# A change to a kernel

A Trainium2 kernel in Tile. Each change is traced through the code before it is run; then its result is given, and at the end why.

## The inputs

From the reference program:

~~~python
D_MODEL = 1024
BATCH = 1
SEQ = 2048
DEPTH = 1
CTX_LEN = 256
GRID_W = 64
EPS = 1e-6
MIX_WIDTH = D_MODEL
GLA_WIDTH = MIX_WIDTH // 2
DIFF_WIDTH = MIX_WIDTH - GLA_WIDTH
GLA_HEADS = 4
GLA_DV = GLA_WIDTH // GLA_HEADS
GLA_DK = GLA_DV // 2
GLA_QK = GLA_HEADS * GLA_DK
GLA_GATE_RANK = 16
GLA_GATE_NORM = 16.0
GLA_CHUNK = 64
DIFF_HEADS = 4
DIFF_DV = DIFF_WIDTH // DIFF_HEADS
DIFF_DH = DIFF_DV // 2
ROPE_BASE = 10000.0
ROPE_AXIS_DIM = DIFF_DH // 2
Q_BLOCK = 128
FFN_HIDDEN = ((8 * D_MODEL // 3 + 255) // 256) * 256
IN_SIZES = (GLA_QK, GLA_QK, GLA_WIDTH, GLA_WIDTH, 2 * GLA_GATE_RANK, DIFF_WIDTH, DIFF_WIDTH, DIFF_WIDTH)
W_IN_COLS = sum(IN_SIZES)
kernel_name = "hymba_gla_diffattn_dit_block"
_drawn_inputs = setup_inputs
def setup_inputs(seed: int = 0) -> dict:
    key = jax.random.key(seed)
    ks = jax.random.split(key, 20)
    f32 = jnp.float32
    nrm = lambda k, shape, s: jax.random.normal(k, shape, f32) * s
    return {
        "x": nrm(ks[0], (BATCH, SEQ, D_MODEL), 1.0),
        "c": nrm(ks[1], (BATCH, D_MODEL), 1.0),
        "ctx": nrm(ks[2], (BATCH, CTX_LEN, D_MODEL), 1.0),
        "c_ctx": nrm(ks[3], (D_MODEL,), 1.0),
        "w_mod": nrm(ks[4], (DEPTH, D_MODEL, 6 * D_MODEL), 0.5 * D_MODEL ** -0.5),
        "b_mod": nrm(ks[5], (DEPTH, 6 * D_MODEL), 0.01),
        "norm1_g": 1.0 + nrm(ks[6], (DEPTH, D_MODEL), 0.02),
        "w_in": nrm(ks[7], (DEPTH, D_MODEL, W_IN_COLS), D_MODEL ** -0.5),
        "gla_gate_up": nrm(ks[8], (DEPTH, 2, GLA_GATE_RANK, GLA_QK), GLA_GATE_RANK ** -0.5),
        "gla_gate_bias": nrm(ks[9], (DEPTH, 2, GLA_QK), 0.1),
        "gla_norm_g": 1.0 + nrm(ks[10], (DEPTH, GLA_DV), 0.02),
        "diff_q_norm_g": 1.0 + nrm(ks[11], (DEPTH, DIFF_DH), 0.02),
        "diff_k_norm_g": 1.0 + nrm(ks[12], (DEPTH, DIFF_DH), 0.02),
        "diff_lambda_q": nrm(ks[13], (DEPTH, 2, DIFF_DH), 0.1),
        "diff_lambda_k": nrm(ks[14], (DEPTH, 2, DIFF_DH), 0.1),
        "diff_norm_g": 1.0 + nrm(ks[15], (DEPTH, DIFF_DV), 0.02),
        "w_out": nrm(ks[16], (DEPTH, MIX_WIDTH, D_MODEL), MIX_WIDTH ** -0.5),
        "norm2_g": 1.0 + nrm(ks[17], (DEPTH, D_MODEL), 0.02),
        "w_ffn_in": nrm(ks[18], (DEPTH, D_MODEL, 2 * FFN_HIDDEN), D_MODEL ** -0.5),
        "w_ffn_out": nrm(ks[19], (DEPTH, FFN_HIDDEN, D_MODEL), FFN_HIDDEN ** -0.5),
    }
def setup_inputs(seed=0):
    import zlib
    import numpy as np
    out = dict(_drawn_inputs(seed))
    spreads = {}
    factors = {'ctx': 4.672,
     'b_mod': 4.206,
     'norm1_g': 8.0,
     'gla_gate_bias': 8.0,
     'gla_norm_g': 8.0,
     'diff_q_norm_g': 8.0,
     'diff_k_norm_g': 8.0,
     'diff_lambda_q': 8.0,
     'diff_lambda_k': 8.0,
     'diff_norm_g': 8.0,
     'norm2_g': 8.0}
    for name, (base, spread) in spreads.items():
        noise = np.random.default_rng([zlib.crc32(name.encode()), seed]).standard_normal(out[name].shape)
        drawn = base * np.exp(spread * noise) if base else spread * noise
        out[name] = __import__('jax').numpy.asarray(drawn.astype(out[name].dtype))
    for name, factor in factors.items():
        out[name] = (out[name] * factor).astype(out[name].dtype)
    return out
~~~

## The kernel

This version passes the check below. Parts that the changes do not touch are left out, as marked.

~~~python
import math
from contextlib import ExitStack
import numpy as np
import concourse.bass as bass
import concourse.tile as tile
from concourse import mybir
from concourse.masks import make_identity
from concourse._compat import with_exitstack
F32 = mybir.dt.float32
F32R = mybir.dt.float32r
AF = mybir.ActivationFunctionType
ALU = mybir.AluOpType
AX = mybir.AxisListType
PSUM = bass.MemoryType.PSUM
DRAM = bass.MemoryType.DRAM
P = 128
D = 1024
KT = 8
SEQ = 2048
CTX = 256
NK = SEQ + CTX
NG = NK // 256
NT = SEQ // P
HID = 2816
NH = HID // P
EPS = 1e-6
LAM_INIT = 0.8 - 0.6 * math.exp(-0.3 * 0)
GCOLS = 1568
# ... lines 29 to 41 stand in the diff
WPOOL = (0,)
VF = tuple(t for t in range(NK // P) if t % 6 in VFP)
VH = tuple(t for t in range(NK // P) if t not in VF)
LEVELS = (1, 2, 4, 8, 16, 32, 64)
@with_exitstack
def dit_block(ctx: ExitStack, tc: tile.TileContext, x, c, cx, c_ctx, w_mod, b_mod, norm1_g, w_in, gate_up,
              gate_bias, gla_g, qn_g, kn_g, lam_q, lam_k, diff_g, w_out, norm2_g, w_fi, w_fo,
              cosf, sinf, lmask, out, dbg=None):
    nc = tc.nc
    V, S, T, G = nc.vector, nc.scalar, nc.tensor, nc.gpsimd
    ST, LR, SR = nc.sync, nc.sync, nc.sync
    load = nc.sync.dma_start
# ... lines 54 to 59 left out
    dram = ctx.enter_context(tc.tile_pool(name="dram", bufs=1, space=DRAM))
# ... lines 61 to 66 left out
    def mul(o, a, b, eng=None):
        (eng or V).tensor_tensor(out=o, in0=a, in1=b, op=ALU.mult)
    def add(o, a, b, eng=None):
        (eng or V).tensor_tensor(out=o, in0=a, in1=b, op=ALU.add)
    def sub(o, a, b, eng=None):
        (eng or V).tensor_tensor(out=o, in0=a, in1=b, op=ALU.subtract)
    def split(hi, lo, src):
        S.activation(hi, src, AF.Copy)
        sub(lo, src, f(hi))
    def mm3(ps, a, b, start, stop, **how):
        T.matmul(ps, a[0], b[0], start=start, stop=False, **how)
        T.matmul(ps, a[0], b[1], start=False, stop=False, **how)
        T.matmul(ps, a[1], b[0], start=False, stop=stop, **how)
# ... lines 80 to 89 left out
    cc = cols[:, 0:16].rearrange("p (s k) -> p k s", k=KT)
    n1g, n2g = cols[:, 16:24], cols[:, 24:32]
    b2col = cols[:, 32:48]
    Tall = ctile("Tall", [P, NT + 2, 4])
# ... lines 94 to 96 left out
    A1 = ctile("A1", [P, 2, KT])
    B1 = ctile("B1", [P, 2, KT])
    A2 = ctile("A2", [P, KT])
    B2 = ctile("B2", [P, KT])
    gw = ctile("gw", [32, 4, 2, 64])
    l0all = ctile("l0all", [P, NT, 4])
    neglam = ctile("neglam", [P, 1])
    glagain = ctile("glagain", [P, P])
    gt_d = [dtile("gt1", [P, D]), dtile("gt2", [P, D])]
    hd = [(dtile(f"hdh{g}", [P, KT, 256], F32R), dtile(f"hdl{g}", [P, KT, 256], F32R)) for g in range(NG)]
    rs_d = [dtile(f"rs{t}", [P, 512]) for t in range(NT)]
    qi_d = [dtile(f"qi{t}", [P, 512]) for t in range(NT)]
    oi_d = [dtile(f"oi{t}", [P, 512]) for t in range(NT)]
    su_d = [(dtile(f"sf{t}", [64, 512]), dtile(f"ub{t}", [64, 512])) for t in range(NT)]
    q_d = [dtile(f"q{u}", [P, 4, SEQ], F32R) for u in "hl"]
    k_d = [dtile(f"k{u}", [P, 4, NK], F32R) for u in "hl"]
    v_d = {"f": dtile("vf", [P, len(VF), 512]), "h": dtile("vh", [P, len(VH), 512], F32R),
           "l": dtile("vl", [P, len(VH), 512], F32R)}
    md_d = [[dtile(f"md{h}_{t}", [P, P]) for t in range(NT)] for h in range(4)]
    x1_d = [dtile(f"x1_{t}", [P, D]) for t in range(NT)]
    h2_d = [[dtile(f"h2_{k}{b}", [P, 4, 512]) for b in range(2)] for k in range(2)]
    act_d = [[dtile(f"act{h}{b}", [P, 4, NH, P]) for b in range(2)] for h in range(2)]
    def rms_rstd(pool, ss, n, width, nm):
        sd = pool.tile([P, width], F32, name=nm + "_sd", tag=nm + "_sd")
        S.activation(sd, ss, AF.Sqrt, bias=eps_t, scale=1.0 / n)
        rs = pool.tile([P, width], F32, name=nm + "_rs", tag=nm + "_rs")
        V.reciprocal(rs, sd)
        return rs
    def modulated(xin, pool, psp, Ac, Bc, dest, done=None, hb=2):
        xn = []
        for t in range(2):
            n_t = pool.tile([P, D], F32, name="xn", tag="xn")
            ss = pool.tile([P, 1], F32, name="ss", tag="ss")
            S.activation(n_t, xin[t], AF.Square, accum_out=ss)
            rs = rms_rstd(pool, ss, D, 1, "n")
            V.tensor_scalar(out=n_t, in0=xin[t], scalar1=rs, scalar2=None, op0=ALU.mult)
            xn.append(n_t)
        yield
        for kp in range(KT // 2):
            ps = psp.tile([P, 2, 256], F32, name="tp", tag="tp")
            ht = pool.tile([P, 2, 256], F32, name="ht", tag="ht", bufs=hb)
            hi, lo = dest(kp)
            for j in range(2):
                k = 2 * kp + j
                for t in range(2):
                    T.transpose(ps[:, j, t * P:(t + 1) * P], xn[t][:, k * P:(k + 1) * P], ident)
            for j in range(2):
                k = 2 * kp + j
                V.tensor_scalar(out=ht[:, j, :], in0=ps[:, j, :], scalar1=Ac[:, k:k + 1], scalar2=Bc[:, k:k + 1],
                                op0=ALU.mult, op1=ALU.add)
            split(hi, lo, ht)
# ... lines 148 to 150 left out
    with ExitStack() as st:
        wsa = st.enter_context(tc.tile_pool(name="s12a", bufs=1, reuse_waits="tile"))
        hsh = st.enter_context(tc.tile_pool(name="s12h", bufs=2, reuse_waits="tile"))
        wsb = st.enter_context(tc.tile_pool(name="s12b", bufs=1, reuse_waits="tile"))
        st1 = st.enter_context(ExitStack())
        wp = st1.enter_context(tc.tile_pool(name="s1w", bufs=1, reuse_waits="tile"))
        wk = st1.enter_context(tc.tile_pool(name="s1k", bufs=2, reuse_waits="tile"))
        raw = st1.enter_context(tc.tile_pool(name="s1r", bufs=2, reuse_waits="tile"))
        ps_mm = st1.enter_context(tc.tile_pool(name="s1mm", bufs=4, space=PSUM, reuse_waits="tile"))
        ps_tp = st1.enter_context(tc.tile_pool(name="s1tp", bufs=2, space=PSUM, reuse_waits="tile"))
        ps_t4 = st1.enter_context(tc.tile_pool(name="s1t4", bufs=2, space=PSUM, reuse_waits="tile"))
# ... lines 162 to 166 left out
        for t in range(2):
            xt = wk.tile([P, D], F32, name="xt", tag="xt")
            S.dma_start(xt, x[0, (NT - 2 + t) * P:(NT - 1 + t) * P, :])
            xin0.append(xt)
# ... lines 171 to 174 left out
        cch = wp.tile([P, KT, 2], F32R, name="cch")
        ccl = wp.tile([P, KT, 2], F32R, name="ccl")
        split(cch, ccl, cc)
        pmod = [ps_mm.tile([P, 512], F32, name="mm", tag="mm") for _ in range(4)]
        for k in range(KT):
# ... lines 180 to 198 left out
            for j in range(4):
                js = slice(j * 512, (j + 1) * 512)
# ... lines 201 to 205 left out
        V.tensor_scalar(out=dgain, in0=cols[:, 48:49], scalar1=1.0 - LAM_INIT, scalar2=None, op0=ALU.mult)
# ... lines 207 to 246 left out
        V.tensor_reduce(out=le, in_=lq.rearrange("p (z d) -> p z d", d=64), axis=AX.X, op=ALU.add)
        S.activation(le, le, AF.Exp)
        V.scalar_tensor_tensor(out=neglam, in0=le[:, 1:2], scalar=-LAM_INIT, in1=le[:, 0:1], op0=ALU.add, op1=ALU.subtract)
# ... lines 250 to 274 left out
                dst = wk.tile([P, D], F32, name="xt", tag="xt")
# ... lines 276 to 290 left out
        tiles = {}
        def build(g):
            s = 1 if g == 0 else 0
            xin = list(xin0) if g == NG - 1 else []
            for t in range(2 - len(xin)):
                xt = wk.tile([P, D], F32, name="xt", tag="xt")
# ... lines 297 to 313 left out
        def proj(g, t, i):
            hh, hl = tiles[g]
# ... lines 316 to 347 left out
            rs = rms_rstd(wk, ss, 64, 8, "qk")
# ... lines 349 to 386 left out
        for _ in build(NG - 1):
# ... lines 388 to 390 left out
        with tc.manual_schedule(engines={mybir.EngineType.PE}):
# ... lines 392 to 418 left out
        wk = st.enter_context(tc.tile_pool(name="s2k", bufs=2, reuse_waits="tile"))
        gl = st.enter_context(tc.tile_pool(name="s2g", bufs=2, reuse_waits="tile"))
        gz = st.enter_context(tc.tile_pool(name="s2z", bufs=1, reuse_waits="tile"))
        ps_mm = st.enter_context(tc.tile_pool(name="s2mm", bufs=3, space=PSUM, reuse_waits="tile"))
        ps_z = st.enter_context(tc.tile_pool(name="s2zz", bufs=1, space=PSUM, reuse_waits="tile"))
        ps_lv = st.enter_context(tc.tile_pool(name="s2lv", bufs=2, space=PSUM, reuse_waits="tile"))
        ps_gm = st.enter_context(tc.tile_pool(name="s2gm", bufs=2, space=PSUM, reuse_waits="tile"))
# ... lines 426 to 439 left out
        def load_h(g):
            if g < 2:
                hts[g] = tiles[g]
            elif g < NG:
                hh = hsh.tile([P, KT, 256], F32R, name="hh", tag="hh")
                hl = hsh.tile([P, KT, 256], F32R, name="hl", tag="hl")
# ... lines 446 to 467 left out
        def gproj(tt, cols_=(3, 0, 1, 2)):
            g, t = divmod(tt, 2)
            lt = tt - 2
            hh, hl = hts[g]
# ... lines 472 to 508 left out
        def gla_chunk(tt):
# ... lines 510 to 512 left out
            if lat:
# ... lines 514 to 522 left out
                at = gl.tile([P, 4, P], F32, name="at", tag="at")
# ... lines 524 to 581 left out
                S0 = gl.tile([P, 4, P], F32, name="S", tag="S")
# ... lines 583 to 585 left out
                S1 = gl.tile([P, 4, P], F32, name="S", tag="S")
# ... lines 587 to 600 left out
                S1 = gl.tile([P, 4, P], F32, name="S", tag="S")
# ... lines 602 to 612 left out
        with tc.manual_schedule(engines={mybir.EngineType.PE}):
            first, second, late = None, None, []
            for slot in range(2 * NG + 2):
# ... lines 616 to 627 left out
                seq = [q_ for q_ in (first, second) * 6 if q_ is not None]
# ... lines 629 to 631 left out
                seq = iter(seq)
                for u in units:
                    acc_ += u
                    while cnt * step + step / 2 < acc_:
                        q_ = next(seq, None)
# ... lines 637 to 646 left out
                first = gla_chunk(slot) if slot < 2 * NG else None
    marks = []
    with ExitStack() as st:
        sm = st.enter_context(tc.tile_pool(name="s3m", bufs=6, reuse_waits="tile"))
        pa = st.enter_context(tc.tile_pool(name="s3pa", bufs=4, reuse_waits="tile"))
        kv = st.enter_context(tc.tile_pool(name="s3kv", bufs=1, reuse_waits="tile"))
        ap = st.enter_context(tc.tile_pool(name="s3a", bufs=3, reuse_waits="tile"))
        sp = st.enter_context(tc.tile_pool(name="s3s", bufs=2, reuse_waits="tile"))
        qp = st.enter_context(tc.tile_pool(name="s3q", bufs=2, reuse_waits="tile"))
        kp_ = st.enter_context(tc.tile_pool(name="s3k", bufs=3, reuse_waits="tile"))
        pb = st.enter_context(tc.tile_pool(name="s3pb", bufs=PB, reuse_waits="tile"))
        ps_s = st.enter_context(tc.tile_pool(name="s3ps", bufs=NS, space=PSUM, reuse_waits="tile"))
        ps_t = st.enter_context(tc.tile_pool(name="s3pt", bufs=NTB, space=PSUM, reuse_waits="tile"))
        ps_o = st.enter_context(tc.tile_pool(name="s3po", bufs=NO, space=PSUM, reuse_waits="tile"))
# ... lines 661 to 676 left out
        def load_v(h, n):
# ... lines 678 to 680 left out
            for u, m, dt, ld in (("f", nf, F32, load), ("h", nh, F32R, loadr), ("l", nh, F32R, loadr)):
                if m:
                    v.append(kv.tile([P, m, P], dt, name=f"v{u}{n}", tag=f"v{u}{n}"))
# ... lines 684 to 692 left out
        def load_q(h, qb, half):
            qd = [[qp.tile([P, 256], F32R, name=f"q{u}{c_}", tag=f"q{u}{c_}") for c_ in range(2)] for u in "hl"]
            o0 = qb * 512 + half * 256
            for u in range(2):
                for c_ in range(2):
                    for r_ in range(2):
                        loadr(qd[u][c_][r_ * 64:(r_ + 1) * 64, :], q_d[u][c_ * 64:(c_ + 1) * 64, h, o0:o0 + 256])
            qs_[h, qb, half] = qd
        def score_stream():
            later, ring = [], iter(range(64))
            for bi, (h, qb, i0, nq) in enumerate(blocks):
                as_[bi] = []
                for i in range(i0, i0 + nq):
                    qd = qs_[h, qb, i // 2]
                    qc = slice(i % 2 * P, (i % 2 + 1) * P)
                    pr = [(pa if next(ring) % (4 + PB) < 4 else pb).tile([P, NK], F32, name="p0", tag="p0"), sp.tile([P, NK], F32, name="p1", tag="p1")]
                    as_[bi].append(pr[0])
                    ls = []
                    for c_ in range(2):
                        mx = sm.tile([P, 5], F32, name="mx", tag="mx")
                        for j, (o0, n) in enumerate(CH):
                            ps = ps_s.tile([P, 512], F32, name="s", tag="s")
                            T.matmul(ps[:, 0:n], qd[0][c_][:, qc], ks_[h, c_][:, o0:o0 + n], start=True, stop=False)
                            T.matmul(ps[:, 0:n], qd[1][c_][:, qc], ks_[h, c_][:, o0:o0 + n], start=False, stop=True)
                            V.tensor_scalar(out=pr[c_][:, o0:o0 + n], in0=ps[:, 0:n], scalar1=1.0, scalar2=-3.0e38,
                                            op0=ALU.mult, op1=ALU.max, accum_out=mx[:, j:j + 1])
                            if j == len(CH) - 1:
                                nm = sm.tile([P, 1], F32, name="nm", tag="nm")
                                V.tensor_reduce(out=nm, in_=mx, axis=AX.X, op=ALU.max, negate=True)
                                l = l0all[:, qb * 4 + i, h:h + 1] if c_ == 0 else sm.tile([P, 1], F32, name="l1", tag="l1")
                                S.activation(pr[c_], pr[c_], AF.Exp, bias=nm, accum_out=l)
                                ls.append(l)
                                if c_ == 1:
                                    later.append([CD, combine(pr, ls, bi == len(blocks) - 1 and i >= i0 + nq - 2)])
# ... lines 727 to 734 left out
        def combine(pr, ls, last):
            def go():
# ... lines 737 to 739 left out
                V.tensor_scalar(out=cf, in0=ls[0], scalar1=r1, scalar2=neglam, op0=ALU.mult, op1=ALU.mult)
                for e, o0, o1 in CSPLIT:
                    p0, p1 = pr[0][:, o0:o1], pr[1][:, o0:o1]
                    if e == 0 or last:
                        V.scalar_tensor_tensor(out=p0, in0=p1, scalar=cf, in1=p0, op0=ALU.mult, op1=ALU.add)
                    else:
                        V.tensor_scalar(out=p1, in0=p1, scalar1=cf, scalar2=None, op0=ALU.mult)
                        add(p0, p1, p0, G)
            return go
        def av_stream():
            ats, po, ending = {}, None, []
            NB = len(blocks) * NKT
            for p in range(NB + LOOK + 4):
                if p < NB:
# ... lines 754 to 758 left out
                    if kt % 6 in VFP:
                        at = ap.tile([P, 4, P], F32, name="at", tag="at", bufs=LOOK + 2)
                        S.activation(at[:, 0:nq, :], pt[:, 0:nq, :], AF.Copy)
                        ats[p] = (at,)
                    else:
                        ah = ap.tile([P, 4, P], F32R, name="ah", tag="at", bufs=LOOK + 2)
                        al = ap.tile([P, 4, P], F32R, name="al", tag="al", bufs=LOOK + 2)
                        split(ah[:, 0:nq, :], al[:, 0:nq, :], pt[:, 0:nq, :])
# ... lines 767 to 773 left out
                if 0 <= a < NB:
# ... lines 775 to 778 left out
                    at, v = [t_[:, 0:nq, :] for t_ in ats.pop(a)], vs_[h, kt]
                    if kt % 6 in VFP:
                        T.matmul(po[:, 0:nq, :], v[0], at[0], start=kt == 0, stop=kt == NKT - 1)
                    else:
                        mm3(po[:, 0:nq, :], v, at, kt == 0, kt == NKT - 1)
                    if kt == NKT - 1:
                        ot = ap.tile([P, 4, P], F32, name="ot", tag="ot", bufs=1)
                        S.activation(ot[:, 0:nq, :], po[:, 0:nq, :], AF.Copy)
                        ending.append([1, av_end(h, qb * 4 + i0, nq, ot)])
                    if qb == 0 and kt % 6 == 5 and h < 3:
                        load_v(h + 1, kt // 6)
                if p >= NB - NKT:
                    marks.append(tc.cur_priority)
                yield
        def av_end(h, t0, nq, ot):
            def go():
                pn = ps_t.tile([P, 4, P], F32, name="t", tag="t")
                for i in range(nq):
                    T.transpose(pn[:, i, :], ot[:, i, :], ident)
                on = ap.tile([P, 4, P], F32, name="on", tag="on", bufs=1)
                S.activation(on[:, 0:nq, :], pn[:, 0:nq, :], AF.Copy)
# ... lines 800 to 812 left out
        with tc.manual_schedule(engines=MS):
            av = av_stream()
            done = 0
            for n, _ in enumerate(score_stream()):
# ... lines 817 to 823 left out
                while due[done] <= n:
                    next(av)
                    done += 1
            for _ in av:
                pass
    with ExitStack() as st:
# ... lines 830 to 863 stand in the diff
                split(*wo[k], w)
        def gla_out(lt, mixt):
            lo, hi = slice(0, 64), slice(64, 128)
            St = gl.tile([P, 4, P], F32, name="S", tag="S")
            load(St[lo].rearrange("p h d -> p (h d)"), su_d[lt][0])
            if lt == NT - 1:
                load(St[hi].rearrange("p h d -> p (h d)"), sb_d)
            else:
                Ub = gl.tile([P, 4, P], F32, name="Ub", tag="Ub")
                load(Ub[hi].rearrange("p h d -> p (h d)"), su_d[lt + 1][1])
                for h in range(4):
                    V.scalar_tensor_tensor(out=St[hi, h, :], in0=state["St"][hi, h, :], scalar=Tall[hi, lt + 3, h:h + 1],
                                           in1=Ub[hi, h, :], op0=ALU.mult, op1=ALU.add)
            state["St"] = St
            qi = gl.tile([P, 4, P], F32, name="qq", tag="qq", bufs=1)
            load(qi.rearrange("p h t -> p (h t)"), qi_d[lt])
            oi = gl.tile([P, 4, P], F32, name="kk", tag="kk", bufs=1)
            load(oi.rearrange("p h d -> p (h d)"), oi_d[lt])
            rt = gl.tile([P, 512], F32, name="vv", tag="vv", bufs=1)
            load(rt, rs_d[lt])
            po = ps_gm.tile([P, 4, P], F32, name="gm", tag="gm")
# ... lines 885 to 891 stand in the diff
            rs = rms_rstd(gl, ss, P, 4, "g")
            mul(rt.rearrange("p (h d) -> p h d", d=P), rt.rearrange("p (h d) -> p h d", d=P),
                glagain[:, None, :].broadcast_to([P, 4, P]), G)
            mul(oi, oi, rs.unsqueeze(2).broadcast_to([P, 4, P]))
            mul(mixt, rt, oi.rearrange("p h d -> p (h d)"))
        ready = {}
        def prep(lt):
# ... lines 899 to 905 stand in the diff
            ml = ph.tile([P, KT, P], F32R, name="ml", tag="ml")
            ss = pp.tile([P, 4], F32, name="ss4", tag="ss4")
            l2 = pp.tile([P, 4], F32, name="l2", tag="l2")
            for h in range(4):
                S.activation(mh[:, h, :], mx[:, 512 + h * P:512 + (h + 1) * P], AF.Square, accum_out=ss[:, h:h + 1])
            V.scalar_tensor_tensor(out=l2, in0=l0all[:, lt, :], scalar=P * EPS, in1=l0all[:, lt, :],
                                   op0=ALU.mult, op1=ALU.mult)
            add(ss, ss, l2)
            sd = pp.tile([P, 4], F32, name="sd4", tag="sd4")
            S.activation(sd, ss, AF.Sqrt, scale=1.0 / P)
            rs = pp.tile([P, 4], F32, name="rs4", tag="rs4")
            V.reciprocal(rs, sd)
            for h in range(4):
                hs = slice(512 + h * P, 512 + (h + 1) * P)
                S.activation(mx[:, hs], mx[:, hs], AF.Copy, scale=rs[:, h:h + 1])
            ready[lt] = (mh, ml, xt)
            for u in (1, 0):
                yield
                pt = ps_tp.tile([P, 4, P], F32, name="tp", tag="tp")
                for j in range(4):
                    k = 4 * u + j
                    T.transpose(pt[:, j, :], mx[:, k * P:(k + 1) * P], ident)
                if u == 0:
                    split(mh[:, 0:4, :], ml[:, 0:4, :], pt)
                else:
                    S.activation(mh[:, 4:8, :], pt, AF.Copy, scale=dgain)
                    V.scalar_tensor_tensor(out=ml[:, 4:8, :], in0=pt, scalar=dgain, in1=f(mh[:, 4:8, :]),
                                           op0=ALU.mult, op1=ALU.subtract)
        def main(lt):
            mh, ml, xt = ready.pop(lt)
            x1 = x1s[lt] = xt
            for j, order in enumerate((ORD0, ORD1)):
                ps = ps_mm.tile([P, 512], F32, name="mm", tag="mm")
                js = slice(j * 512, (j + 1) * 512)
                for k in order:
                    mm3(ps, (mh[:, k, :], ml[:, k, :]), (wo[k][0][:, js], wo[k][1][:, js]), k == order[0], k == order[-1])
                    if k == order[-1]:
                        mul(ps, ps, gt1[:, js])
                        add(x1[:, js], ps, xt[:, js])
                        if j == 1:
                            G.dma_start(x1_d[lt], x1)
                    yield
        def mod2(g):
            b, o0 = (g % 4) // 2, (g % 2) * 256
            xn = []
            for t in range(2):
                n_t = xnp.tile([P, D], F32, name="xn", tag="xn")
# ... lines 953 to 959 stand in the diff
                ps = ps_tp.tile([P, 2, 256], F32, name="tp", tag="tp")
                kk, k0 = kp // 2, 2 * (kp % 2)
                if g >= 4:
                    ht = hb[kk][b][:, k0:k0 + 2, o0:o0 + 256]
                else:
                    ht = htp.tile([P, 2, 256], F32, name="ht", tag="ht")
                for j in range(2):
                    k = 2 * kp + j
                    for t in range(2):
                        T.transpose(ps[:, j, t * P:(t + 1) * P], xn[t][:, k * P:(k + 1) * P], ident)
                for j in range(2):
                    k = 2 * kp + j
                    V.tensor_scalar(out=ht[:, j, :], in0=ps[:, j, :], scalar1=A2[:, k:k + 1], scalar2=B2[:, k:k + 1],
                                    op0=ALU.mult, op1=ALU.add)
                if g < 4:
                    store(h2_d[kk][b][:, k0:k0 + 2, o0:o0 + 256], ht)
                if g == 4 and kp == 3:
                    early_ops()
                yield
        def early_ops():
            (b11, b12), (b21, b22) = hb
            split(*slots[0], b11)
# ... lines 982 to 1013 stand in the diff
                slots[i] = slot(sl0 if i < 2 else sl1, i)
            if i == 1:
                add(b11, b11, b12)
            if i == 4:
                sub(b12, b22, b11)
            if i == 5:
                sub(b21, b21, b11)
            split(*slots[i], (b11, b11, b21, b12, b12, b21, b22)[i])
        def last_group():
            xt = h2p.tile([P, 2, D], F32, name="lx", tag="hb00")
            xn = h2p.tile([P, 2, D], F32, name="lxn", tag="hb01")
            ht = h2p.tile([P, KT, 256], F32, name="lht", tag="hb10")
            ss = tmp.tile([P, 2], F32, name="lss", tag="lss")
            for t in range(2):
                load(xt[:, t, :], x1_d[t])
            for t in range(2):
                S.activation(xn[:, t, :], xt[:, t, :], AF.Square, accum_out=ss[:, t:t + 1])
            rs = rms_rstd(tmp, ss, D, 2, "l")
            for t in range(2):
                V.tensor_scalar(out=xn[:, t, :], in0=xt[:, t, :], scalar1=rs[:, t:t + 1], scalar2=None, op0=ALU.mult)
            yield
            for kp in range(KT // 2):
                ps = ps5.tile([P, 2, 256], F32, name="p1", tag="p1")
                for j in range(2):
                    for t in range(2):
                        k = 2 * kp + j
                        T.transpose(ps[:, j, t * P:(t + 1) * P], xn[:, t, k * P:(k + 1) * P], ident)
                for j in range(2):
                    k = 2 * kp + j
                    V.tensor_scalar(out=ht[:, k, :], in0=ps[:, j, :], scalar1=A2[:, k:k + 1], scalar2=B2[:, k:k + 1],
                                    op0=ALU.mult, op1=ALU.add)
# ... lines 1045 to 1047 left out
        work = [(1, j) for j in range(NH)] + [(0, j) for j in reversed(range(NH))]
        raws, kept, sums = {}, {}, {}
        def fetch(n):
            j = work[n][1]
            w = rwp.tile([P, KT, 2, P], F32, name="wi", tag="wi")
            for u in range(2):
                load(w[:, :, u, :], w_fi[0, :, u * HID + j * P:u * HID + (j + 1) * P].rearrange("(k p) n -> p k n", p=P))
            raws[n] = w
        def weights(n, i):
            if n == NH:
                return
            if i == 0:
                w = raws.pop(n)
                a11, a12, a21, a22 = [w[:, 4 * k:4 * k + 4, u, :] for u in range(2) for k in range(2)]
                sums[n] = a11, None, a12, None, a21, a22, None
            a11, s2, a12, s3, a21, a22, _ = sums[n]
            if i == 1:
                s2 = tmp.tile([P, 4, P], F32, name="s2", tag="s2")
                s3 = tmp.tile([P, 4, P], F32, name="s3", tag="s3")
                sub(s3, a11, a21)
                add(a21, a21, a22)
                sub(s2, a21, a11)
                sums[n] = a11, s2, a12, s3, a21, a22, s2
            if i == 6:
                sub(s2, a12, s2)
            kept[n, i] = [opp.tile([P, 4, P], F32R, name=f"w{u}", tag=f"w{u}") for u in "hl"]
            split(*kept[n, i], sums[n][i])
        banks, e = [None] * 4, {}
        def product(n, i):
            bk, new = SEQ_P[i]
            if new:
                banks[bk] = ps5.tile([P, 512], F32, name=f"p{bk}", tag=f"p{bk}")
            ps = banks[bk]
            wh_, wl_ = kept[n - 1, i] if n == NH else kept[n, i]
            if n == i == 0:
                for u, v in ((wh_, 0), (wh_, 1), (wl_, 0)):
                    for k in range(4):
                        T.matmul(ps, u[:, k, :], slots[0][v][:, k, :], start=u is wh_ and v == k == 0,
                                 stop=u is wl_ and k == 3)
                return ps
            for k in range(4):
                mm3(ps, (wh_[:, k, :], wl_[:, k, :]), (slots[i][0][:, k, :], slots[i][1][:, k, :]),
                    new and k == 0, k == 3, skip_group_check=not new)
            return ps
        def etile(nm, bufs):
            e[nm] = ep.tile([P, 512], F32, name=nm, tag=nm, bufs=bufs)
            return e[nm]
        def finish(n, i, ps):
            half, j = work[n]
            if i == 0:
                S.activation(etile("e1", 2), ps, AF.Copy)
# ... lines 1099 to 1111 left out
                add(e["e1"], ps, e["e1"])
                S.activation(e["e1"], e["e1"], AF.Silu)
                mul(e["e2"], e["e2"], e["e1"])
                store(act_d[half][1][:, :, j, :], e["e2"].rearrange("p (t n) -> p t n", n=P))
        HC = NH // 2
        downs, chunks = {}, {}
        def tokens(lt, c_, ar, pair):
# ... lines 1119 to 1136 stand in the diff
                if n == 3 and i == 0:
                    hb0 = h2_blocks()
                    for k in range(2):
                        for b in range(2):
                            load(hb0[k][b], h2_d[k][b])
                if n == 6 and i == 0:
                    sub(hb0[0][1], hb0[1][1], hb0[0][1])
                ps = product(n, i)
                finish(n, i, ps)
                if n == NH - 1:
# ... lines 1147 to 1209 stand in the diff
_INS = ["x", "c", "ctx", "c_ctx", "w_mod", "b_mod", "norm1_g", "w_in", "gla_gate_up", "gla_gate_bias", "gla_norm_g",
        "diff_q_norm_g", "diff_k_norm_g", "diff_lambda_q", "diff_lambda_k", "diff_norm_g", "w_out", "norm2_g",
        "w_ffn_in", "w_ffn_out"]
def _constants():
    t = np.arange(SEQ)
    row = (t // 64).astype(np.float32)
    col = (t % 64).astype(np.float32)
# ... lines 1217 to 1224 left out
def kernel(**inputs):
# ... lines 1226 to 1229 left out
    for name in _INS:
        a = np.ascontiguousarray(inputs[name])
        arrays[f"in_{name}"] = a
        args.append(nc.dram_tensor(f"in_{name}", a.shape, mybir.dt.from_np(a.dtype), kind="ExternalInput").ap())
    for name, a in _constants().items():
        arrays[f"const_{name}"] = a
        args.append(nc.dram_tensor(f"const_{name}", a.shape, mybir.dt.from_np(a.dtype), kind="ExternalInput").ap())
    res = nc.dram_tensor("res", (1, SEQ, D), F32, kind="ExternalOutput").ap()
# ... lines 1238 to 1241 left out
~~~

## The check

Each version is built for the chip and then run in the instruction-level simulator with its race detector on. The run must end, and the outputs must be finite and agree with the reference within bounds. A version can fail by a data race, a semaphore race, a deadlock, NaN or inf, wrong values, a read of memory that it has not written, or a refusal by the build. The simulator fills memory that was never written with NaN and refuses most reads of bytes that still belong to an earlier tile. Tile gives a tile its slot at its first write; tiles of one tag take their slots in the order in which the code first writes them, while other ready work may be reordered; a deadlock over slots is found when the kernel is built.

## Change 1, to the kernel above

~~~diff
--- before.py
+++ after.py
@@ -29,13 +29,12 @@
 NS, NTB, NO = 4, 3, 1
 GA, GB, EQB, DEFER = 2, 5, 2, 4
 ORD0, ORD1 = (4, 5, 6, 7, 3, 2, 1, 0), (0, 1, 2, 3, 4, 5, 6, 7)
-AHEAD = 3
+AHEAD, EARLY = 3, 6
 PREP, MOD = (0, 7, 13), (1, 8, 10, 12, 14)
 BKP, BX, TLAG, MT = (7, 15, 23, 31), 42, 18, (2, 10, 18, 24, 44)
 FIRST, LAST = (4,), (4,)
 CD, LAG, LOOK = 4, 12, 2
 MS = {mybir.EngineType.PE}
-MS5 = {mybir.EngineType.PE, mybir.EngineType.DVE, mybir.EngineType.Activation}
 BKL = (3, 6, 9, 12)
 PB, VFP = 6, (0, 3)
 CSPLIT = ((2, 0, 1152), (2, 1152, 2304))
@@ -830,34 +829,37 @@
         h2p = st.enter_context(tc.tile_pool(name="s45h", bufs=1, reuse_waits="tile"))
         pad = st.enter_context(tc.tile_pool(name="s45pad", bufs=1, side="right"))
         G.memset(pad.tile([P, 56], F32, name="pad"), 0.0)
+        sl0 = st.enter_context(tc.tile_pool(name="s45o", bufs=1, reuse_waits="tile"))
         rsk = st.enter_context(ExitStack())
         st6 = st.enter_context(ExitStack())
-        sl0 = st6.enter_context(tc.tile_pool(name="s45o", bufs=1, reuse_waits="tile"))
         def h2_blocks():
             return [[h2p.tile([P, 4, 512], F32, name=f"hb{k}{b}", tag=f"hb{k}{b}") for b in range(2)] for k in range(2)]
         def slot(pool, i):
-            return [pool.tile([P, 4, 512], F32R, name=f"o{i}{u}", tag=f"o{i}{u}") for u in "hl"]
-        hb = h2_blocks()
+            return [first.pop((i, u)) if (i, u) in first else
+                    pool.tile([P, 4, 512], F32R, name=f"o{i}{u}", tag=f"o{i}{u}") for u in "hl"]
+        hb, first = h2_blocks(), {}
         slots = {i: slot(sl0, i) for i in range(2)}
         st1 = st.enter_context(ExitStack())
-        xp = [st1.enter_context(tc.tile_pool(name=f"s4x{u}", bufs=2, side="right", reuse_waits="tile")) for u in range(2)]
-        xnp = st1.enter_context(tc.tile_pool(name="s4n", bufs=2, side="right", reuse_waits="tile"))
+        xlp = rsk.enter_context(tc.tile_pool(name="s4xl", bufs=1, side="right", reuse_waits="tile"))
         gp = st1.enter_context(tc.tile_pool(name="s4gt", bufs=1, reuse_waits="tile"))
         htp = st1.enter_context(tc.tile_pool(name="s4ht", bufs=2, reuse_waits="tile"))
         wp = st1.enter_context(tc.tile_pool(name="s4w", bufs=1, reuse_waits="tile"))
         ph = st1.enter_context(tc.tile_pool(name="s4h", bufs=2, reuse_waits="tile"))
-        pp = st1.enter_context(tc.tile_pool(name="s4p", bufs=2, reuse_waits="tile"))
-        gl = st1.enter_context(tc.tile_pool(name="s4g", bufs=2, reuse_waits="tile"))
-        wk = st1.enter_context(tc.tile_pool(name="s4k", bufs=2, reuse_waits="tile"))
         ps_gm = st1.enter_context(tc.tile_pool(name="s4gm", bufs=1, space=PSUM, reuse_waits="tile"))
         ps_tp = st1.enter_context(tc.tile_pool(name="s4tp", bufs=3, space=PSUM, reuse_waits="tile"))
         ps_mm = st1.enter_context(tc.tile_pool(name="s4mm", bufs=4, space=PSUM, reuse_waits="tile"))
+        st1e = st1.enter_context(ExitStack())
+        xp = st1e.enter_context(tc.tile_pool(name="s4x", bufs=4, side="right", reuse_waits="tile"))
+        xnp = st1e.enter_context(tc.tile_pool(name="s4n", bufs=2, side="right", reuse_waits="tile"))
+        pp = st1e.enter_context(tc.tile_pool(name="s4p", bufs=2, reuse_waits="tile"))
+        gl = st1e.enter_context(tc.tile_pool(name="s4g", bufs=2, reuse_waits="tile"))
+        wk = st1e.enter_context(tc.tile_pool(name="s4k", bufs=2, reuse_waits="tile"))
         gt1 = gp.tile([P, D], F32, name="gt1")
         load(gt1, gt_d[0])
         state = {}
         wo = {k: tuple(wp.tile([P, D], F32R, name=f"wo{u}_{k}") for u in "hl") for k in ORD1}
         for n, k in enumerate(ORD0):
-            pool, tag = {3: (xnp, "xn"), 2: (xnp, "xn"), 1: (ph, "mh"), 0: (ph, "ml")}.get(k, (xp[k // 2 % 2], "xt"))
+            pool, tag = {3: (xnp, "xn"), 2: (xnp, "xn"), 1: (ph, "mh"), 0: (ph, "ml")}.get(k, (xp, "xt"))
             w = pool.tile([P, D], F32, name="wr", tag=tag)
             load(w, w_out[0, k * P:(k + 1) * P, :])
             with tc.high_priority(offset=tc.cur_priority - marks[3 + 2 * n]):
@@ -885,7 +887,7 @@
             for h in range(4):
                 T.matmul(po[:, h, :], qi[:, h, :], St[:, h, :], start=True, stop=True)
             add(oi, po, oi)
-            sq = gl.tile([P, 4, P], F32, name="at", tag="at", bufs=1)
+            sq = mixt.rearrange("p (h d) -> p h d", d=P)
             S.activation(sq, oi, AF.Square)
             ss = gl.tile([P, 4], F32, name="gss", tag="gss")
             V.tensor_reduce(out=ss, in_=sq, axis=AX.X, op=ALU.add)
@@ -899,7 +901,7 @@
             mx = pp.tile([P, D], F32, name="mx", tag="mx")
             for h in range(4):
                 load(mx[:, 512 + h * P:512 + (h + 1) * P], md_d[h][lt])
-            xt = xp[lt // 2 % 2].tile([P, D], F32, name="xt", tag="xt")
+            xt = (xp if lt else xlp).tile([P, D], F32, name="xt", tag="xt")
             load(xt, x[0, lt * P:(lt + 1) * P, :])
             gla_out(lt, mx[:, 0:512])
             mh = ph.tile([P, KT, P], F32R, name="mh", tag="mh")
@@ -953,7 +955,7 @@
                 ss = wk.tile([P, 1], F32, name="ss", tag="ss")
                 S.activation(n_t, x1s[2 * g + t], AF.Square, accum_out=ss)
                 rs = rms_rstd(wk, ss, D, 1, "n")
-                S.activation(n_t, x1s[2 * g + t], AF.Copy, scale=rs)
+                V.tensor_scalar(out=n_t, in0=x1s[2 * g + t], scalar1=rs, scalar2=None, op0=ALU.mult)
                 xn.append(n_t)
             yield
             for kp in range(KT // 2):
@@ -982,32 +984,7 @@
             sub(b12, b22, b12)
             add(b11, b11, b12)
             split(*slots[1], b11)
-        x1s = {}
-        with tc.manual_schedule(engines=MS):
-            for _ in prep(NT - 1):
-                pass
-            for lt in reversed(range(NT)):
-                seq = {}
-                if lt:
-                    p_ = prep(lt - 1)
-                    for n in PREP:
-                        seq.setdefault(n, []).append(p_)
-                if lt % 2 and lt + 1 < NT:
-                    m_ = mod2((lt + 1) // 2)
-                    for n in MOD:
-                        seq.setdefault(n, []).append(m_)
-                for n, _ in enumerate(main(lt)):
-                    for q_ in seq.get(n, ()):
-                        next(q_, None)
-        st1.close()
         SEQ_P = ((0, True), (1, True), (0, False), (2, True), (3, True), (2, False), (3, False))
-        sl1 = st6.enter_context(tc.tile_pool(name="s5o", bufs=1, reuse_waits="tile"))
-        rwp = rsk.enter_context(tc.tile_pool(name="s5r", bufs=2, side="right", reuse_waits="tile"))
-        opp = st6.enter_context(tc.tile_pool(name="s5w", bufs=7, side="right", reuse_waits="tile"))
-        tmp = st6.enter_context(tc.tile_pool(name="s5t", bufs=1, side="right", reuse_waits="tile"))
-        ep = st6.enter_context(tc.tile_pool(name="s5e", bufs=1, side="right", reuse_waits="tile"))
-        ps5 = st6.enter_context(tc.tile_pool(name="s5ps", bufs=2, space=PSUM, reuse_waits="tile"))
-        slots[6] = slot(sl1, 6)
         def rebuild(blocks, i, fresh):
             (b11, b12), (b21, b22) = blocks
             if fresh:
@@ -1119,18 +1096,65 @@
             load(ar, act_d[lt // 8][lt // 4 % 2][:, lt % 4, c_ * HC:(c_ + 1) * HC])
             split(*pair, ar)
             chunks[lt, c_] = pair
+        def first_pair(t):
+            return [h2p.tile([P, HC, P], F32R, name=f"c{t}{u}", tag=f"hb{t}{u}") for u in range(2)]
+        waiting = []
+        def down_weights(dd, js):
+            b, m = js[0] // len(js) % 2, len(js)
+            w = sl0.tile([P, m, 512], F32, name="wo", tag=f"o{b}h")
+            load(w, w_fo[0, js[0] * P:(js[0] + m) * P, dd * 512:(dd + 1) * 512].rearrange("(j p) n -> p j n", p=P))
+            if dd == 0 and js[0] == 0 or dd == 1 and js[0] in (2, 4):
+                for z in range(0, m, 2):
+                    v = (z if dd == 0 else js[0] - 2) // 2
+                    wt = sl0.tile([P, 2, 2, 512], F32R, name="wot", tag=f"o{v}l")
+                    for q in range(2):
+                        split(wt[:, q, 0], wt[:, q, 1], w[:, z + q])
+                        downs[dd, js[z + q]] = wt[:, q, 0], wt[:, q, 1]
+            else:
+                waiting.extend((dd, j, w[:, z]) for z, j in enumerate(js))
+        def place_weights():
+            for dd, j, w in waiting:
+                wt = wop.tile([P, 2, 512], F32R, name="wot", tag="wot")
+                split(wt[:, 0], wt[:, 1], w)
+                downs[dd, j] = wt[:, 0], wt[:, 1]
+            waiting.clear()
+        x1s = {}
+        with tc.manual_schedule(engines=MS):
+            for _ in prep(NT - 1):
+                pass
+            for lt in reversed(range(1, NT)):
+                seq = {}
+                p_ = prep(lt - 1)
+                for n in PREP:
+                    seq.setdefault(n, []).append(p_)
+                if lt % 2 and lt + 1 < NT:
+                    m_ = mod2((lt + 1) // 2)
+                    for n in MOD:
+                        seq.setdefault(n, []).append(m_)
+                for n, _ in enumerate(main(lt)):
+                    for q_ in seq.get(n, ()):
+                        next(q_, None)
+            st1e.close()
+            rwp = rsk.enter_context(tc.tile_pool(name="s5r", bufs=2, side="right", reuse_waits="tile"))
+            opp = st6.enter_context(tc.tile_pool(name="s5w", bufs=6, side="right", reuse_waits="tile"))
+            tmp = st6.enter_context(tc.tile_pool(name="s5t", bufs=1, side="right", reuse_waits="tile"))
+            fetch(0)
+            for n, _ in enumerate(main(0)):
+                if n % 2 == 0 and n // 2 < EARLY:
+                    weights(0, n // 2)
+        st1.close()
+        sl1 = st6.enter_context(tc.tile_pool(name="s5o", bufs=1, reuse_waits="tile"))
+        ep = st6.enter_context(tc.tile_pool(name="s5e", bufs=1, side="right", reuse_waits="tile"))
+        ps5 = st6.enter_context(tc.tile_pool(name="s5ps", bufs=2, space=PSUM, reuse_waits="tile"))
+        first[6, "h"] = sl1.tile([P, 4, 512], F32R, name="o6h", tag="o6h")
         flat = [(n, i) for n in range(len(work)) for i in range(7)]
-        with tc.manual_schedule(engines=MS5):
-            with tc.high_priority(offset=100):
-                fetch(0)
-                for m in range(AHEAD):
-                    weights(*flat[m])
+        with tc.manual_schedule(engines=MS):
             fetch(1)
             late = last_group()
             for m, (n, i) in enumerate(flat):
                 if n == 0 and i < 5:
-                    rebuild(hb, i + 2, i != 4)
-                if m + AHEAD < len(flat):
+                    rebuild(hb, i + 2, True)
+                if EARLY <= m + AHEAD < len(flat):
                     weights(*flat[m + AHEAD])
                 if n == 1 and i < 6:
                     next(late, None)
@@ -1147,63 +1171,59 @@
                     rebuild(hb0, i, True)
                 if i == 6 and n + 2 < len(work) and n + 2 != NH:
                     fetch(n + 2)
-                if n == len(work) - 1 and i in (0, 4):
-                    t = i // 4
-                    ar = rwp.tile([P, KT * 2 * P], F32, name="ar", tag="wi")
-                    tokens(8 + t, 0, ar[:, 0:HC * P].rearrange("p (j t) -> p j t", t=P),
-                           [h2p.tile([P, 2048], F32R, name=f"c{t}{u}", tag=f"hb{t}{u}")[:, 0:HC * P]
-                            .rearrange("p (j t) -> p j t", t=P) for u in range(2)])
+                if n == len(work) - 3 and i == 0:
+                    tokens(8, 0, h2p.tile([P, HC, P], F32, name="ar", tag="hb10"), first_pair(0))
+                if n == len(work) - 1:
+                    if i in (1, 2):
+                        down_weights(0, range(4 * i - 4, 4 * i))
+                    if i == 4:
+                        ar = rwp.tile([P, KT * 2 * P], F32, name="ar", tag="wi")
+                        tokens(9, 0, ar[:, 0:HC * P].rearrange("p (j t) -> p j t", t=P), first_pair(1))
         st6.close()
         rsk.close()
         gtp = st.enter_context(tc.tile_pool(name="s6g", bufs=1, reuse_waits="tile"))
-        op_ = st.enter_context(tc.tile_pool(name="s6o", bufs=2, reuse_waits="tile"))
-        wrp = st.enter_context(tc.tile_pool(name="s6r", bufs=3, reuse_waits="tile"))
+        acp = st.enter_context(tc.tile_pool(name="s6a", bufs=4, reuse_waits="tile"))
+        wop = st.enter_context(tc.tile_pool(name="s6w", bufs=NH - 2, reuse_waits="tile"))
         arp = st.enter_context(tc.tile_pool(name="s6ar", bufs=2, reuse_waits="tile"))
-        acp = st.enter_context(tc.tile_pool(name="s6a", bufs=4, reuse_waits="tile"))
-        wop = st.enter_context(tc.tile_pool(name="s6w", bufs=NH + 2, reuse_waits="tile"))
         ps6 = st.enter_context(tc.tile_pool(name="s6ps", bufs=4, space=PSUM, reuse_waits="tile"))
-        def down_weights(dd, j):
-            w = wrp.tile([P, 512], F32, name="wo", tag="wo")
-            load(w, w_fo[0, j * P:(j + 1) * P, dd * 512:(dd + 1) * 512])
-            wt = wop.tile([P, 2, 512], F32R, name="wot", tag="wot")
-            split(wt[:, 0], wt[:, 1], w)
-            downs[dd, j] = wt[:, 0], wt[:, 1]
         def next_tokens(lt, c_):
             tokens(lt, c_, arp.tile([P, HC, P], F32, name="ar", tag="ar"),
                    [acp.tile([P, HC, P], F32R, name=f"a{u}", tag=f"a{u}") for u in "hl"])
         pairs = [(dd, lt) for dd in range(2) for lt in (*range(8, 16, 2), *range(0, 8, 2))]
-        with tc.manual_schedule(engines=MS5):
+        with tc.manual_schedule(engines=MS):
             for n, (dd, lt) in enumerate(pairs):
                 js = slice(dd * 512, (dd + 1) * 512)
-                ps, x1t = [], []
+                ps = [ps6.tile([P, 512], F32, name="o", tag="o") for _ in range(2)]
+                x1t = []
                 for c_ in range(2):
                     nx = (n, 1) if c_ == 0 else (n + 1, 0)
                     if n == 0 and c_ == 0:
-                        for j in range(HC):
-                            down_weights(0, j)
+                        place_weights()
                     if nx[0] < len(pairs):
                         for t in range(2):
                             next_tokens(pairs[nx[0]][1] + t, nx[1])
                     if n == 0 and c_ == 0:
-                        for j in range(HC, NH):
-                            down_weights(0, j)
+                        for j in range(8, NH, 4):
+                            down_weights(0, range(j, min(j + 4, NH)))
+                            place_weights()
                         gt2 = gtp.tile([P, D], F32, name="gt2")
                         load(gt2, gt_d[1])
-                    if c_ == 0:
+                    if c_ == 1:
                         for t in range(2):
-                            ps.append(ps6.tile([P, 512], F32, name="o", tag="o"))
-                            x1t.append(op_.tile([P, 512], F32, name="x1t", tag="x1t"))
+                            x1t.append(h2p.tile([P, 512], F32, name="x1t", tag=f"hb{t}0"))
                             load(x1t[t], x1_d[lt + t][:, js])
                     for j in range(c_ * HC, (c_ + 1) * HC):
                         ah, al = zip(*[chunks[lt + t, c_] for t in range(2)])
                         for t in range(2):
                             mm3(ps[t], (ah[t][:, j - c_ * HC, :], al[t][:, j - c_ * HC, :]), downs[dd, j], j == 0, j == NH - 1)
-                        if n == 5 and j < 2:
-                            down_weights(1, j)
-                        if n == 7 and j + 2 < NH:
-                            down_weights(1, j + 2)
+                        if n == 5 and j == 0:
+                            down_weights(1, range(2))
+                            place_weights()
+                        if n == 7 and j % 2 and j + 1 < NH:
+                            down_weights(1, range(j + 1, j + 3))
+                            place_weights()
                 for t in range(2):
-                    o = op_.tile([P, 512], F32, name="ot", tag="ot", bufs=2)
+                    o = h2p.tile([P, 512], F32, name="ot", tag=f"hb{t}1")
                     mul(o, ps[t], gt2[:, js])
                     add(x1t[t], o, x1t[t])
                     store(out[0, (lt + t) * P:(lt + t + 1) * P, js], x1t[t])
~~~

### Trace

1. The diff, hunk by hunk.
 - Constants: `EARLY = 6` added, `MS5` dropped, so only PE is manually ordered in stages 5 and 6.
 - Pools: `sl0` moves from `st6` to `st`; `slot` can take tiles from the dict `first`; `xp` becomes one pool of 4; `xlp` is new; `pp`, `gl`, `wk`, `xp`, `xnp` go under `st1e`.
 - `wr` tag choice: `(xp, "xt")`.
 - `gla_out`: `sq` becomes a view of `mixt`.
 - `prep`: `xt` for lt 0 comes from `xlp`.
 - `mod2`: the scaling moves from ScalarE to VectorE.
 - Old main loop and stage 5 pools removed here, re-added lower.
 - New `first_pair`, `down_weights`, `place_weights`; main loop split at lt 0; `opp` goes from `bufs=7` to `bufs=6`; six early `weights(0, i)`.
 - Stage 5 tail and stage 6: tags `o0h`..`o1l`, `hb00`..`hb11`, `wop` of `NH - 2`, `x1t`/`ot` in `h2p`.

2. Pool nesting. Left: `h2p, sl0, gp, htp, wp, ph, pp, gl, wk`. Right: `pad, xlp, xp, xnp`. `st1e.close()` removes `wk, gl, pp` on the left and `xnp, xp` on the right, all on top. Then `rwp, opp, tmp` open on the right. `st1.close()` removes `ph..gp` and PSUM; `sl1`, `ep`, `ps5` follow. `st6.close()` removes `ep, tmp, opp` from the right and `sl1` from the left; `rsk.close()` then removes `rwp, xlp`. Last in, first out holds throughout. The SBUF total cannot be formed from the printed lines.

3. `first` was a stage 2 name; does it hurt? `hb, first = h2_blocks(), {}` rebinds it before `slot` first runs. `first[6, "h"]` is popped by `slot(sl1, 6)` in `rebuild(hb, 6, True)` at n=0, i=4, and `slots[6]` is read at product (0,6). Both halves are written by `split(*slots[i], ...)` first. It closes.

4. `xp` with 4 slots. The raw weights k=4..7 take four and free on their `split`. During main(13) xt 15, 14, 13 and 12 are live; `mod2(7)` runs there, reading 15 and 14, so xt 11 in main(12) finds a slot. For lt 0 `xlp` serves, and its tile survives `st1e.close()`. `mod2(1)` completes within main(1): MOD has five entries, one for the opening and four for kp. It closes.

5. `sq = mixt.rearrange(...)`: Square writes `mx[:, 0:512]`, the reduce reads it, and `mul(mixt, rt, ...)` overwrites it afterwards. Tile tracks the WAR. The `mod2` VectorE operation has one SBUF tensor and a [P,1] scalar, which is legal.

6. Early weights. main(0) yields 16 times; n=0,2,..,10 call `weights(0, 0..5)`. Six tiles of each of `wh` and `wl` fill six slots. (0,6) is issued at m=3, since `EARLY <= m + AHEAD` gives 6 <= 6. It needs kept[0,0]'s slot, which product(0,0) at m=0 releases earlier in PE order. `fetch(0)` precedes it, and `s2`, `s3` come from `tmp`. It closes at n=0.

7. Does six also serve a middle trip? At n=5, the tile for (n,i+3) needs the slot of the tile six places back, (n,i-3) in flat order, whose only reader is product of that index, already issued. Fine for ordinary n.

8. Trip n=NH-1=21 and n=22. `work` runs (1,0)..(1,21), then (0,21)..(0,0), so both trips use column block 21. `weights` does `if n == NH: return`, and `product` does `wh_, wl_ = kept[n - 1, i] if n == NH else kept[n, i]`. So kept[21,i] is read by product(21,i) and again by product(22,i), for all seven i.
 Does any slot free up between? `kept[n, i] = [opp.tile([P, 4, P], F32R, name=f"w{u}", tag=f"w{u}") for u in "hl"]` allocates one `wh` and one `wl` per (n,i). Sequence:
 - (21,0)..(21,5) take six slots of each tag, as products of n=20 release their own tiles.
 - (21,6) is issued at m with (21,3), and is the seventh.
 - To be written, it needs one of the six. Their last readers are product(22,0)..product(22,5).
 - PE is in `MS`, so it runs in the code's order: product(21,6) stands ahead of product(22,0), and product(21,6) reads kept[21,6].
 So kept[21,6] waits on product(22,0), which waits in the PE order on product(21,6), which waits on kept[21,6]. The choice of free slot does not matter: all six are held to n=22. The old `bufs=7` was exactly the number of live tiles here.

9. Could something break that cycle? `rebuild(hb0, i, True)` at n=21 only replaces `slots`, not `kept`. No copy of kept[21,i] is made; `product` and `weights` are printed whole, and the loop has `for m, (n, i) in enumerate(flat)` with `ps = product(n, i)` unconditional. Freed ScalarE and VectorE order does not help, because the blocked write is a split needing a slot and PE stays fixed. Two early products do not change n=21. The cycle stands.

10. Stage 5 tail. At n=43, i=1, `down_weights(0, range(0,4))` follows product(43,1): `o0h` was read at i=0, and `o0l`, `o1l` by i=0 and 1. At i=2 `range(4,8)` takes `o1h`, last read at i=1. No later product reads slots 0 or 1. `hb10` at n=41 was last used by the rebuild at n=21, and act_d for tokens 8 and 9 of half 1 was finished by n=21. It closes.

11. Stage 6. `wop`: dd=0 uses j=4..21, 18 tiles; n=5 adds (1,0),(1,1), giving 20 = `NH - 2`. At n=7, j=5, `range(6,8)` takes the slots of (0,4),(0,5), whose matmuls at j=4,5 are issued. At j=1 and 3 the tiles `o0l` and `o1l` replace downs[0,0..1] and [0,2..3] just used. At j=19 `range(20,22)` is the last. `x1t` in `hb00`, `hb10` is taken at c_=1, after the c_=0 matmuls that read the `first_pair` chunks there. It closes.

12. Weighing. The pool stack, tag reuse in `sl0`, `h2p` and `wop`, and operands close. The `opp` pool at six does not: seven tiles per tag must be live across n=21 to 22, on every schedule, with PE order fixed. Tile detects slot deadlocks at build, so the forecast is a deadlock there, at kept[21,6]. An SBUF shortage cannot be excluded, but no printed line shows one.

Verdict before the run: it deadlocks (chance of passing: 3 in 100).

### Result

The version deadlocked.

~~~text
DeadlockException: Deadlock detected!
Tile o6h_22034 (needed by I-22036, InstActivation from kernel.py::73) is waiting for a slot of tag 'o6h' (without tag= or offset=, a tile's tag is its name) of pool 's5o' (bufs=1); all of that tag's slots are held by o6h_18860.
Tile s2_22117 (needed by I-22121, InstTensorTensor from kernel.py::71) is waiting for a slot of tag 's2' (without tag= or offset=, a tile's tag is its name) of pool 's5t' (bufs=1); all of that tag's slots are held by s2_21841.
Tile wh_21955 (needed by I-21957, InstActivation from kernel.py::73) is waiting for a slot of tag 'wh' (without tag= or offset=, a tile's tag is its name) of pool 's5w' (bufs=6); all of that tag's slots are held by wh_21823, wh_21846, wh_21866, wh_21886, wh_21909, wh_21932.
Tile wi_22303 (needed by I-22304, InstDMACopy from kernel.py::1031) is waiting for a slot of tag 'wi' (without tag= or offset=, a tile's tag is its name) of pool 's5r' (bufs=2); all of that tag's slots are held by wi_22038, wi_22162.
Tile wo_25025 (needed by I-25026, InstDMACopy from kernel.py::1105) is waiting for a slot of tag 'o0h' of pool 's45o' (bufs=1); all of that tag's slots are held by o0h_21905.
Tile s3_22259 (needed by I-22260, InstTensorTensor from kernel.py::71) is waiting for a slot of tag 's3' (without tag= or offset=, a tile's tag is its name) of pool 's5t' (bufs=1); all of that tag's slots are held by s3_22118.
Tile wo_25055 (needed by I-25056, InstDMACopy from kernel.py::1105) is waiting for a slot of tag 'o1h' of pool 's45o' (bufs=1); all of that tag's slots are held by o1h_21927.
Tile x1t_25310 (needed by I-25311, InstDMACopy from kernel.py::1214) is waiting for a slot of tag 'hb00' of pool 's45h' (bufs=1); all of that tag's slots are held by c00_24723.
If the tiles on a line above must be live at the same time, raise bufs= for their tag or give some of them another tag.
  line 1258, in kernel: with tile.TileContext(nc) as tc:
~~~

## Trying a fix

Step 8 found it: `wh_21955` is kept[21,6], and `wh_21823` to `wh_21932` are the six holders in `s5w` (bufs=6). A repair can free one before product(21,6). Releasing kept[21,4] and splitting its intact raw sum again for trip 22 adds none of the space that a seventh slot takes.

~~~diff
--- before.py
+++ after.py
@@ -1033,4 +1033,7 @@
         def weights(n, i):
             if n == NH:
+                if i == 4:
+                    kept[n, i] = [opp.tile([P, 4, P], F32R, name=f"w{u}", tag=f"w{u}") for u in "hl"]
+                    split(*kept[n, i], sums[n - 1][i])
                 return
             if i == 0:
@@ -1056,5 +1059,5 @@
                 banks[bk] = ps5.tile([P, 512], F32, name=f"p{bk}", tag=f"p{bk}")
             ps = banks[bk]
-            wh_, wl_ = kept[n - 1, i] if n == NH else kept[n, i]
+            wh_, wl_ = kept[n, i] if (n, i) in kept else kept[n - 1, i]
             if n == i == 0:
                 for u, v in ((wh_, 0), (wh_, 1), (wl_, 0)):
~~~

kept[21,4] ends at product(21,4), so kept[21,6] gets its slot in time. kept[22,4] is issued at (22,1) and can use the slot that product(22,0) frees. Its source `a21` is final after i == 1, and its raw tile stays until that split; fetch(24) comes later, at (22,6). No space is added. A fault hidden until now in the stage 6 slots or the SBUF total remains the chief risk. Chance of passing: 77 in 100.

The patched version passed the check.

The run confirms that six slots suffice once kept[21,4] ends at product(21,4), and that no second fault, space included, was hidden. It does not cover a chip, where the patched version was not run. The patch cures the fault and keeps `bufs=6`. Freeing a slot is not the only possible repair: `bufs=7` would break this hold as well, but it was not run with the rest of the change. The patch has a price: product(22,4) needs a repeated split, whose slot comes after product(22,0), and fetch(24) must wait for that split to release raw tile 21.

## Why change 1 failed

A pool needs as many slots per tag as it has tiles that must be live together under the fixed TensorE order. That follows from the code: `return` for `n == NH` and `kept[n - 1, i] if n == NH` carry a whole trip's seven pairs into the next one. Before the change `bufs=7` matched that count exactly. The patched version keeps six pairs across the trips and makes the remaining one, the pair of `i == 4`, again.

On a chip. The build stops while the instructions are being ordered, so no program exists and nothing reaches a chip.

The trace in hindsight. Step 8 decided it, and the patched version, which breaks the hold at one pair only, bears it out.

One aside is false. Step 9 says "Two early products do not change n=21"; the code has no early product. `EARLY` moves six `weights(0, ...)` calls ahead, and `product` is called only in the `flat` loop. The conclusion does not depend on it.

Step 2 could not form the SBUF total, and step 12 left a shortage open. The patched version keeps every pool at its size and passed, which settles that doubt. Step 10's claim about act_d rests partly on the left-out lines of `finish`.

To carry over. When a change lowers `bufs` of a rotating operand pool in a kernel with fixed TensorE order, count the tiles live at the trip that reuses an earlier trip's operands, as well as at an ordinary trip.
